# A change to a kernel

A Trainium2 kernel in raw Bass. Each change is traced through the code before it is run; then its result is given, and at the end why.

## The inputs

From the reference program:

~~~python
D_MODEL = 2048
BATCH = 1
SEQ = 256
DEPTH = 1
N_META = 16
CHUNK = 64
HG_CHUNK = 16
LEAD_PAD = CHUNK - N_META
EPS = 1e-6
NEG = -1e30
LB_FLOOR = 1e-30
HG_HEADS = 4
HG_KDIM = 128
HG_VDIM = 128
HG_KEY = HG_HEADS * HG_KDIM
HG_WIDTH = HG_HEADS * HG_VDIM
ML_HEADS = 4
ML_QK = 64
ML_V = 128
ML_QK_W = ML_HEADS * ML_QK
ML_WIDTH = ML_HEADS * ML_V
GATE_CAP = 15.0
SSM_HEADS = 16
SSM_HEADDIM = 64
SSM_WIDTH = SSM_HEADS * SSM_HEADDIM
SSM_STATE = 128
SSM_GROUPS = 4
SSM_BC = SSM_GROUPS * SSM_STATE
CONV_W = 4
CONV_CH = SSM_WIDTH + 2 * SSM_BC
D_MIX = HG_WIDTH + ML_WIDTH + SSM_WIDTH
IN_SPLITS = (HG_KEY, HG_KEY, HG_WIDTH, HG_WIDTH,
             ML_QK_W, ML_QK_W, ML_WIDTH, ML_WIDTH, ML_HEADS, ML_HEADS,
             SSM_WIDTH, CONV_CH, SSM_HEADS)
D_IN = sum(IN_SPLITS)
N_GROUPS_MOE = 4
EXPERTS_PER_GROUP = 8
N_EXPERTS = N_GROUPS_MOE * EXPERTS_PER_GROUP
TOP_K = 2
D_EXPERT = 512
MOE_BLOCK = 128
kernel_name = 'hymba_hgrn2_mlstm_ssd_hmoe'
~~~

The reference program's inputs, by name, type and shape:

~~~text
x: float32 [1, 256, 2048]
meta_tokens: float32 [16, 2048]
hg_lb_logits: float32 [1, 512]
norm_mix_w: float32 [1, 2048]
w_in: float32 [1, 2048, 6680]
hg_norm_w: float32 [1, 512]
ml_b_i: float32 [1, 4]
ml_b_f: float32 [1, 4]
ml_norm_w: float32 [1, 512]
ssm_conv_w: float32 [1, 4, 2048]
ssm_conv_b: float32 [1, 2048]
ssm_dt_bias: float32 [1, 16]
ssm_a_log: float32 [1, 16]
ssm_d: float32 [1, 16]
ssm_norm_w: float32 [1, 1024]
w_out: float32 [1, 2048, 2048]
norm_ffn_w: float32 [1, 2048]
moe_w_group: float32 [1, 2048, 4]
moe_b_group: float32 [1, 4]
moe_w_router: float32 [1, 4, 2048, 8]
moe_b_router: float32 [1, 4, 8]
moe_w1: float32 [1, 32, 2048, 512]
moe_w3: float32 [1, 32, 2048, 512]
moe_w2: float32 [1, 32, 512, 2048]
final_norm_w: float32 [2048]
~~~

## The kernel

This version passes the check below. Parts that the changes do not touch are left out, as marked.

~~~python
import numpy as np
import concourse.bass as bass
from concourse import mybir
from contextlib import ExitStack
class Steps:
    def __init__(self, eng, sem):
        self.eng, self.sem, self.n, self.reg, self.per = eng, sem, 0, None, 0
    def link(self, ins):
        ins.then_inc(self.sem, 1)
        self.n += 1
        self.eng.wait_ge(self.sem, self.n if self.reg is None else self.reg * self.per + self.n)
    def enter(self, reg, per):
        self.reg, self.per, self.before = reg, per, self.n
# ... lines 14 to 17 left out
def hymba_moe_layer(nc, x, meta_tokens, hg_lb_logits, norm_mix_w, w_in, hg_norm_w, ml_b_i, ml_b_f,
# ... lines 19 to 27 left out
    P = 128
    D = x.shape[2]
    NM = meta_tokens.shape[0]
    SEQ = x.shape[1]
    T = NM + SEQ
    KD = D // P
    TT = [(t, min(P, T - t)) for t in range(0, T, P)]
    NT = len(TT)
    TL = TT[-1][1]
    EPS = 1e-6
    HGH, MLH, SSH, SSG = 4, ml_b_i.shape[1], ssm_d.shape[1], 4
# ... lines 39 to 44 left out
    NA = SEQ // P
    CAP = 32
    QR = P // CAP
# ... lines 48 to 54 left out
    IG0 = 32
    NFD = MLH + SSH
    Z0, X0, B0, C0 = 0, 8, 16, 20
    HQ, HF, HV, HG_, MQ, MK, MV, MO = 24, 28, 32, 36, 40, 42, 44, 48
    NP_ = 52
    MIXED = [HG_ + i for i in range(4)] + [MO + i for i in range(4)] + [Z0 + i for i in range(8)]
# ... lines 61 to 66 stand in the diff
    SLOT = 4096
    NSLOT = 6
    WS0, WS1, WD = 272, 144, TL
    PW_ = WS0 + WS1 + WD
    ctx = ExitStack()
    with ctx:
        def sb(name, shape, dt=f32):
            return ctx.enter_context(nc.sbuf_tensor(name, shape, dt))
        def sem(name):
            return ctx.enter_context(nc.semaphore(name))
        RING = NSLOT * SLOT
        big = sb("big", [P, RING + 2 * KD * T + NP_ * T])
        ring = big[:, 0:RING]
        uT = big[:, RING:RING + KD * T].rearrange("p (k t) -> p k t", t=T)
        hT = big[:, RING + KD * T:RING + 2 * KD * T].rearrange("p (k t) -> p k t", t=T)
        pflat = big[:, RING + 2 * KD * T:RING + (2 * KD + NP_) * T]
        proj = pflat.rearrange("p (a t) -> p a t", t=T)
        def slot(j):
# ... lines 85 to 97 stand in the diff
        cumT = EPb[:, 0:4 * T].rearrange("p (h t) -> p h t", h=4)
        CBr = scr(4 * PW_)
# ... lines 100 to 107 left out
        mden = PHb[:, 4 * T:5 * T]
# ... lines 109 to 114 left out
        ident = sb("ident", [P, P])
        ones = sb("ones", [P, T])
        before = sb("before", [P, P])
# ... lines 118 to 120 left out
        par_rows = CBr[:, 0:P]
        lb_rows = CBr[:, P:2 * P]
        epsc = sb("epsc", [P, 1])
        fss = sb("fss", [P, NA, 4])
# ... lines 125 to 139 stand in the diff
        gZ = sb("gZ", [NFD, T])
        gQ = hv[0:NFD, 1, 0:T]
        gL = hv[0:MLH, 2, 0:T]
        gG = sb("gG", [MLH, T])
        colc = sb("colc", [P, NT, 2 * NFD + MLH])
        pb = [ctx.enter_context(nc.psum_tensor(f"bank{i}", [P, 512], f32)) for i in range(8)]
# ... lines 146 to 181 left out
        selq = sb("selq", [P, CAP])
        cnt = sb("cnt", [P, NE])
        ss2 = sb("ss2", [P, NA, 4])
        rs2 = sb("rs2", [P, NA])
        ssum = sb("ssum", [P, NA])
        spare = sb("spare", [P, 2])
# ... lines 188 to 197 stand in the diff
            "rs2 iotas gmax pairs ranks gmax_e ov_ready gatew_in f_done out_sem "
            "par_in routerw_in in_a in_b in_ev pool_steps "
            "ident_ready consts act_steps conv_done params_zeroed rms_ready gate_cols_in lb_diff lb_exp "
            "alog_exp gf_ready gcols_ready li_ready fd_x fd_tanh fd_e em_t em_exp in_tile conv_acc "
            "xv_T xv_ev e_ready e_exp sq_ready sum_ready rs_ready ssm_gated hsig hg_gate hlin hln z_gate "
            "hv_T hv_ev lv_d lv_e ml_e ml_exp ml_o ml_abs ml_h mo_gate hg_done "
# ... lines 204 to 214 stand in the diff
        L = ro(NA * LG).rearrange("p (a c) -> p a c", a=NA)
        rt_ex = ro(NA * 5).rearrange("p (a c) -> p a c", a=NA)
# ... lines 217 to 287 left out
        def further_passes(V, step, i0):
# ... lines 289 to 295 left out
            for i in range(i0, NOV, AHEAD):
                step.link(V.scalar_tensor_tensor(S_, O_, float(i), F_, ALU.is_equal, ALU.mult))
                for q, src in enumerate((io_c, io_b)):
                    step.link(V.scalar_tensor_tensor(Sj, S_, 1.0, src[:, :], ALU.mult, ALU.mult,
                                                     accum_out=ovf[:, q, i:i + 1]))
# ... lines 301 to 311 left out
            return moe_w2[0, e, :, :].rearrange("(p h k) d -> p h (k d)", p=P, h=2)[:, h, :]
        def columns(w, c):
# ... lines 314 to 331 stand in the diff
                    for g in range(GRP):
                        sp.dma_start(wr[:, :, GRP + g * EPG:GRP + (g + 1) * EPG],
                                     moe_w_router[0, g].rearrange("(k p) e -> p k e", p=P)).then_inc(s["routerw_in"], 16)
                if c >= 2:
                    sp.wait_ge(s["in_tile"], 2 * c - 2)
                w, col = (w_in, COLS[2 * c]) if 2 * c < NIN else (w_out, P * (2 * c - NIN))
                sp.dma_start(wchunk(c % 2), columns(w, col)).then_inc((s["in_a"], s["in_b"])[c % 2], 16)
                if 2 * c == NIN + 2:
                    sp.wait_ge(s["norm_done"], 1)
# ... lines 341 to 343 left out
            sp.wait_ge(s["in_tile"], NIN + NOUT - 2)
            sp.dma_start(eslot(2)[:, 0:SLOT], rows_of(0, 0)).then_inc(m_in[2], 16)
            sp.wait_ge(s["in_tile"], NIN + NOUT)
            sp.dma_start(eslot(2)[:, SLOT:ESLOT], rows_of(0, 1)).then_inc(half_in, 16)
# ... lines 348 to 381 left out
        def _(pool):
# ... lines 383 to 386 left out
            V.affine_select(out=ident[:, :], in_=ident[:, :], compare_op=ALU.not_equal, fill=1.0, base=0,
                            pattern=[[-1, P]], channel_multiplier=1).then_inc(s["ident_ready"], 1)
# ... lines 389 to 395 stand in the diff
                V.affine_select(out=mcaus[:, c:c + n], in_=mcaus[:, c:c + n], compare_op=ALU.is_ge, fill=0.0,
                                base=0, pattern=[[1, n]], channel_multiplier=-1)
# ... lines 398 to 404 left out
            last.then_inc(s["consts"], 1)
            V.iota(io_e[:, :], pattern=[[1, NE]], base=0, channel_multiplier=0, allow_small_or_imprecise_dtypes=True)
            V.iota(io_r[:, :], pattern=[[1, NB * CAP]], base=0, channel_multiplier=0,
                   allow_small_or_imprecise_dtypes=True)
# ... lines 409 to 422 stand in the diff
                    pool.wait_ge(s["t_ev"], NA * g + a + 1)
                    V.tensor_tensor(u2[:, a, :].rearrange("t (c p) -> t c p", p=P)[:, :, 32 * g:32 * (g + 1)],
# ... lines 425 to 435 left out
        @block.scalar
# ... lines 437 to 445 stand in the diff
                        (par_rows[PW:PW + 64, :], ssm_conv_w[0].rearrange("j (r c) -> (j r) c", c=P)),
                        (par_rows[PB:PB + 16, :], ssm_conv_b[0].rearrange("(r c) -> r c", c=P)),
# ... lines 448 to 450 left out
                        (brow[:, GRP:GRP + NE], moe_b_router[0].rearrange("g e -> (g e)").partition_broadcast(P))]
            for dst, src in par_dmas:
# ... lines 453 to 466 stand in the diff
            act.wait_ge(s["lb_diff"], 1)
# ... lines 468 to 476 stand in the diff
            act.wait_ge(s["fd_x"], 2)
            step.link(V.activation(gQ[:, :], gX[:, :], ACT.Abs))
# ... lines 479 to 491 stand in the diff
            def level_exp(l):
                act.wait_ge(s["lv_d"], l + 1)
                n = LWID[l]
                V.activation(W[l % 2][:, :, 0:n], W[l % 2][:, :, 0:n], ACT.Exp).then_inc(s["lv_e"], 1)
            def v_out(c):
                a, n = c % 3, TT[c % 3][1]
                act.wait_ge(s["hv_T"], c + 1)
                V.activation((hv, mv)[c // 3][0:n, a, :], pb[(7, 7, 7, 4, 5, 4)[c]][0:n, :],
                             ACT.Copy).then_inc(s["hv_ev"], 1)
            def x_out(m):
# ... lines 502 to 504 left out
                V.activation(xv[0:n, a, part * 512:(part + 1) * 512], pb[4 + m % 4][0:n, :],
                             ACT.Copy).then_inc(s["xv_ev"], 1)
            def pair_exp(p):
                act.wait_ge(s["e_ready"], p + 1)
                V.activation(E2[:, :, 0:WS0 + WS1], E2[:, :, 0:WS0 + WS1], ACT.Exp)
                V.activation(E2[0:TL, :, WS0 + WS1:PW_], E2[0:TL, :, WS0 + WS1:PW_],
                             ACT.Exp).then_inc(s["e_exp"], 1)
            def gate_exp(h):
                act.wait_ge(s["ml_e"], h + 1)
                V.activation(E2[:, h % 2, 0:WS0 + WS1], E2[:, h % 2, 0:WS0 + WS1], ACT.Exp, scale=-1.0)
                V.activation(E2[0:TL, h % 2, WS0 + WS1:PW_], E2[0:TL, h % 2, WS0 + WS1:PW_], ACT.Exp,
                             scale=-1.0).then_inc(s["ml_exp"], 1)
            def den_abs(h):
                act.wait_ge(s["ml_o"], h + 1)
                V.activation(mden[:, :], pb[7][:, 0:T], ACT.Abs).then_inc(s["ml_abs"], 1)
            def squares(made, count, src, sq):
                act.wait_ge(made, count)
                V.activation(sq, src, ACT.Square).then_inc(s["sq_ready"], 1)
            def inverse_rms(no, tiles, rs):
                for g in range(4):
                    act.wait_ge(s["sum_ready"], 4 * no + g + 1)
                    last = V.activation(rs[:, g, :], pb[4 + g][:, 0:T], ACT.Ln, scale=1.0 / (P * tiles),
# ... lines 527 to 545 stand in the diff
            for u in range(12, 28):
                tile_out(u)
# ... lines 548 to 602 left out
            for g in range(4):
# ... lines 604 to 607 left out
                for a in range(NA):
                    act.wait_ge(s["t_ps"], NA * g + a + 1)
                    V.activation((xs, hs1)[a], pb[5 + a][:, :], ACT.Square,
                                 accum_out=ss2[:, a, g:g + 1]).then_inc(s["ss_sq"], 1)
# ... lines 612 to 661 left out
            def square(j):
                a, d = j // 4, j % 4
                act.wait_ge(s["y_acc"], count * 8 + (8 * (NE - 1) + j + 1))
                V.activation(fsq[:, a, d * 512:(d + 1) * 512], h2[:, a, d * 512:(d + 1) * 512], ACT.Square,
                             accum_out=fss[:, a, d:d + 1]).then_inc(s["f_sq"], 1)
            def root(a):
                act.wait_ge(s["f_sum"], a + 1)
                V.activation(frs[:, a:a + 1], frs[:, a:a + 1], ACT.Sqrt, scale=1.0 / D, bias=epsc[:, 0:1]).then_inc(
# ... lines 670 to 678 left out
            for q in range(2):
                V.activation(fout[:, 0, q * 1024:(q + 1) * 1024], fout[:, 0, q * 1024:(q + 1) * 1024], ACT.Copy,
                             scale=frs[:, 0:1]).then_inc(s["f_act"], 1)
        @block.vector
        def _(dve):
# ... lines 684 to 709 stand in the diff
            step.link(V.tensor_tensor(lb4[:, 0, :], lb4[:, 1, :], lb4[:, 2, :], ALU.mult))
# ... lines 711 to 717 left out
            V.tensor_scalar(gcols[:, 1:2], gcols[:, 1:2], -1.0, None, ALU.mult)
# ... lines 719 to 725 stand in the diff
            step.link(V.tensor_scalar(gA[:, :], gQ[:, :], 2.0, None, ALU.add))
            step.link(V.reciprocal(gZ[:, :], gA[:, :]))
# ... lines 728 to 740 left out
            V.tensor_tensor(gZ[0:MLH, :], gG[:, :], gX[0:MLH, :], ALU.add).then_inc(s["em_t"], 1)
            dve.wait_ge(s["em_exp"], 1)
            V.tensor_scalar(gZ[0:MLH, :], gZ[0:MLH, :], 1e37, None, ALU.min).then_inc(s["g_rows"], 1)
# ... lines 744 to 780 left out
            def level_scale(l):
                dve.wait_ge(s["lv_e"], l + 1)
                wl, wr_ = halves(W[l % 2], l)
                kl, _ = halves(proj[:, HF:HF + 4, :], l)
                _, qr = halves(proj[:, HQ:HQ + 4, :], l)
                V.tensor_tensor(wl, wl, kl, ALU.mult)
                V.tensor_tensor(wr_, wr_, qr, ALU.mult).then_inc(s["lv_w"], 1)
            def level_store(l):
# ... lines 789 to 812 left out
                last.then_inc(s["lv_ev"], 1)
            def head_copy(h):
# ... lines 815 to 827 stand in the diff
                dve.wait_ge(s["e_exp"], p + 1)
                if p:
                    dve.wait_ge(s["y_ready"], p)
# ... lines 831 to 836 left out
                last.then_inc(s["pt_ready"], 1)
            def ssm_out(c):
                dve.wait_ge(s["y_ready"], c + 1)
                V.scalar_tensor_tensor(proj[:, X0 + c, :], proj[:, X0 + c, :], dcol[:, c:c + 1],
                                       pb[6 + c % 2][:, 0:T], ALU.mult, ALU.add).then_inc(s["y_ev"], 1)
            def gate_decay(h):
                if h < 2:
                    dve.wait_ge(s["pt_ready"], SSH // 2)
                else:
# ... lines 846 to 852 stand in the diff
                dve.wait_ge(s["ml_exp"], h + 1)
                dve.wait_ge(s["ml_ps"], h + 1)
# ... lines 855 to 861 left out
                                mcaus[:, 0:WS0 + WS1], ALU.mult)
# ... lines 863 to 871 stand in the diff
                dve.wait_ge(s["rs_ready"], no + 1)
# ... lines 873 to 884 left out
            dve.wait_ge(s["in_ev"], 4 + AT[HQ] + 4)
            V.tensor_scalar(proj[:, HQ:HQ + 4, :], proj[:, HQ:HQ + 4, :], float(P) ** -0.5, None,
                            ALU.mult).then_inc(s["hlin_q"], 1)
# ... lines 888 to 908 left out
            for g in range(SSG):
                dve.wait_ge(s["cb_ready"], g + 1)
# ... lines 911 to 913 left out
            last.then_inc(s["cb_ev"], 1)
            dve.wait_ge(s["cb_ev"], 1)
            for p in range(SSH // 2):
                ssm_decay(p)
                if p:
# ... lines 919 to 924 stand in the diff
            for h in range(HGH):
                last = V.tensor_tensor(proj[:, HG_ + h, :], proj[:, HG_ + h, :], proj[:, HQ + h, :], ALU.mult)
            last.then_inc(s["hg_gated"], 1)
# ... lines 928 to 935 left out
            dve.wait_ge(s["y_ev"], SSH // 2)
# ... lines 937 to 955 left out
                dve.wait_ge(s["in_tile"], NIN + u + 1)
                V.tensor_tensor(hT[:, u, NM:T], hT[:, u, NM:T], pb[u % 4][:, 0:SEQ], ALU.add).then_inc(s["in_ev"], 1)
# ... lines 958 to 1068 left out
        def _(pe):
            V = nc.tensor
            def product(outs, pairs, start=True, stop=True):
                n = len(pairs)
                for j, (a, b) in enumerate(pairs):
# ... lines 1074 to 1106 stand in the diff
                last = None
# ... lines 1108 to 1111 left out
            def by_token(dst_bank, tile0, tiles, a):
                t, n = TT[a]
# ... lines 1114 to 1122 stand in the diff
                    last = V.matmul(out_[:, t:t + n], v(a, r), scores(r, c, n), start=j == 0, stop=j == NT - 1)
                return last
# ... lines 1125 to 1127 left out
                by_token(pb[(7, 7, 7, 4, 5, 4)[c]], (HV, MV)[c // 3], 4, c % 3).then_inc(s["hv_T"], 1)
            def level(l):
# ... lines 1130 to 1136 stand in the diff
                b = 4
                ks = proj[:, HF:HF + 4, :] if l < 0 else W[l % 2]
# ... lines 1139 to 1155 left out
                last.then_inc(s["lvd_ps"] if l < 0 else s["lv_ps"], 1)
            def head_out(h):
                if h < 2:
                    pe.wait_ge(s["lv_ev"], NLEV + 1)
                    pe.wait_ge(s["hv_ev"], NT)
                else:
                    pe.wait_ge(s["ho_ev"], h - 1)
                causal(pb[4 + h % 2], lambda a, r: hv[0:r, a, h * P:(h + 1) * P],
                       lambda r, c, n: PHs[0:r, h, c:c + n]).then_inc(s["ho_ps"], 1)
            def norm_sums(no, sq, tiles):
                pe.wait_ge(s["sq_ready"], no + 1)
                for g in range(4):
                    product(pb[4 + g][:, 0:T],
                            [(ones[:, 0:P], sq[:, g * tiles + j, :]) for j in range(tiles)]).then_inc(s["sum_ready"], 1)
            def x_by_token(m):
# ... lines 1171 to 1181 stand in the diff
                    pe.wait_ge(s["y_ev"], p - 1)
                bank = pb[6 + p % 2]
# ... lines 1184 to 1189 left out
                last.then_inc(s["y_ready"], 1)
            def gate_products(h):
                if h >= 2:
# ... lines 1193 to 1199 stand in the diff
                    last = V.matmul(pb[4 + h % 2][0:r, c:c + n], proj[q:q + 64, MK + h // 2, TT[a][0]:TT[a][0] + r],
                                    proj[q:q + 64, MQ + h // 2, t:t + n], start=True, stop=True)
                last.then_inc(s["ml_ps"], 1)
            def gate_sums(h):
                pe.wait_ge(s["ml_pt"], h + 1)
                if h:
                    pe.wait_ge(s["ml_h"], h)
                else:
                    pe.wait_ge(s["y_ev"], SSH // 2)
                causal(pb[6], lambda a, r: mv[0:r, a, h * P:(h + 1) * P],
# ... lines 1210 to 1217 stand in the diff
                V.transpose(pb[6][0:n, 64 * a + NFD:64 * a + 2 * NFD], gA[:, t:t + n], ident[0:NFD, 0:NFD])
# ... lines 1219 to 1234 stand in the diff
                tile(u)
                if u < 15:
                    if u == 12:
                        pe.wait_ge(s["in_ev"], 4 + 12)
# ... lines 1239 to 1247 left out
                if u == 25:
                    pe.wait_ge(s["ho_ev"], HGH)
# ... lines 1250 to 1258 left out
            for u in range(28, 40):
                tile(u)
                if u == 28:
                    pe.wait_ge(s["xv_ev"], 2 * NT)
                    pe.wait_ge(s["conv_done"], 16)
                    for g in range(SSG):
                        for c, a, t, n in SC:
                            r = TT[a][1]
# ... lines 1267 to 1281 stand in the diff
            for u in range(40, 52):
                tile(u)
# ... lines 1284 to 1323 left out
                mixed(u, range(4, 8)).then_inc(s["in_tile"], 1)
# ... lines 1325 to 1327 left out
                mixed(u, (0, 1, 2, 3, 8, 9, 10, 11, 12, 13, 14, 15, 4, 5, 6, 7)).then_inc(s["in_tile"], 1)
# ... lines 1329 to 1467 left out
~~~

## The check

Each version is built for the chip and then run in the instruction-level simulator with its race detector on. The run must end, and the outputs must be finite and agree with the reference within bounds. A version can fail by a data race, a semaphore race, a deadlock, NaN or inf, wrong values, a read of memory that it has not written, or a refusal by the build. The simulator fills memory that was never written with NaN and refuses most reads of bytes that still belong to an earlier tile.

## Change 1, to the kernel above

~~~diff
--- before.py
+++ after.py
@@ -61,6 +61,8 @@
     ORDER = [(HF, 4), (HQ, 4), (HV, 4), (X0, 8), (B0, 4), (C0, 4), (MQ, 2), (MK, 2), (MV, 4), (HG_, 4), (Z0, 8), (MO, 4)]
     TILES = [t0 + i for t0, n in ORDER for i in range(n)]
     COLS = [C_Z + P * t if t < HQ else P * (t - HQ) for t in TILES]
+    FROM = [NM if t in range(Z0, Z0 + 8) or t in range(HQ, HQ + 4) or t in range(HG_, HG_ + 4)
+            or t in range(MQ, MQ + 2) or t in range(MO, MO + 4) else 0 for t in range(NP_)]
     AT = {t0: sum(m for _, m in ORDER[:i]) for i, (t0, n) in enumerate(ORDER)}
     NIN, NOUT = NP_, KD
     PM, PF, PH_, PL, PS, PW, PB = 0, 16, 32, 36, 40, 48, 112
@@ -85,13 +87,21 @@
             return ring[:, j * SLOT:(j + 1) * SLOT]
         def wchunk(j):
             return slot(j).rearrange("p (k c) -> p k c", k=KD)
-        xin = ring[:, 4 * SLOT:4 * SLOT + NT * D].rearrange("p (a d) -> p a d", a=NT)
+        xin = ring[:, 4 * SLOT:4 * SLOT + NA * D].rearrange("p (a d) -> p a d", a=NA)
+        MC = P // NM
+        xmeta = ring[:, 5 * SLOT:5 * SLOT + D // MC]
+        vT = proj[:, 8:8 + KD, :]
         at = [2 * SLOT]
         def scr(n):
             at[0] += n
             assert at[0] <= NSLOT * SLOT
             return ring[:, at[0] - n:at[0]]
-        rows_sb = scr(2 * MLH * T).rearrange("p (r t) -> p r t", t=T)
+        rowsA = scr(2 * MLH * T)
+        rowsB = scr(2 * T)
+        ssm_rows = [v.rearrange("p (r t) -> p r t", t=T)
+                    for v in (rowsA[:, 0:2 * T], rowsA[:, 2 * T:4 * T], rowsB)]
+        gate_rows = rowsA[:, MLH * T:2 * MLH * T].rearrange("p (r t) -> p r t", t=T)
+        floor_rows = rowsA[:, 0:MLH * T].rearrange("p (r t) -> p r t", t=T)
         EPb = scr(4 * PW_)
         E2 = EPb[:, 0:2 * PW_].rearrange("p (a c) -> p a c", a=2)
         P2 = EPb[:, 2 * PW_:4 * PW_].rearrange("p (a c) -> p a c", a=2)
@@ -125,15 +135,18 @@
         frs = sb("frs", [P, NA])
         par = sb("par", [P, P + 4])
         lb4 = sb("lb4", [P, 4, 4])
-        wg = sb("wg", [P, KD, IG0 + MLH])
+        wg = sb("wg", [P, KD, 32])
+        gsel = sb("gsel", [P, IG0 + MLH])
         wr = sb("wr", [P, KD, 36])
         brow = sb("brow", [P, 36])
         dB = sb("dB", [P, SSH])
         dcol = sb("dcol", [P, SSH // 2])
         gcols = sb("gcols", [NFD, 4])
-        ss3 = sb("ss3", [P, NT])
-        rs3 = sb("rs3", [P, NT])
-        dg = EPb[:, 0:NT * P].rearrange("p (a c) -> p a c", a=NT)
+        ss3 = sb("ss3", [P, NA + 1])
+        dg = EPb[:, 0:NA * P].rearrange("p (a c) -> p a c", a=NA)
+        dgm = EPb[:, NA * P:NA * P + NM]
+        sel16 = EPb[:, NA * P + NM:NA * P + 2 * NM]
+        gpart = EPb[:, 3 * P:3 * P + T]
         Rb = sb("Rb", [P, T])
         gX = sb("gX", [NFD, T])
         gA = hv[0:NFD, 0, 0:T]
@@ -188,10 +201,11 @@
         ov_e = sb("ov_e", [P, NOV], i32)
         ov_b = sb("ov_b", [P, NOV], i32)
         ov_n = sb("ov_n", [P, 1], i32)
+        rows_d = nc.dram_tensor("gate_rows", (SSH + 2 * MLH, T), f32, kind="Internal").ap()
         LH = LV + [P, 2 * P]
         NLEV = len(LH)
         LWID = [T if h <= 8 or h == 2 * P else 2 * P for h in LH]
-        PAR_DMAS = 11
+        PAR_DMAS = 10
         HEADS_AT = [[e for e in range(SSH) if 3 + e * 12 // SSH == u] for u in range(16)]
         LEVELS_AT = [[-1, 0], [1, 2], [3, 4], [5, 6], [7, 8]]
         s = {n: sem(n) for n in (
@@ -204,11 +218,13 @@
             "nw_in wr_ready t_ps t_ev u2_ev ss_sq fw_in oh_ready wo_ready xs_ps xs_ev xT_ps xT_ev "
             "h1_ps h3_ps h1_ev h3_ev hT_ps silu_ev hT_ready wt_ev y_ps ys_ev cb_ps y_acc "
             "f_sq f_g f_rs f_act f_sum f_rms ss_sum rms2 "
-            "dve_steps x_T x_ev par_T par_ev diag_ready R_ready uT_ready g_rows g_col g_colev "
-            "cb_ready cb_ev bc_ready y_ready pt_ready y_ev lv_ps lv_w lvd_ps lv_ev ho_ps ho_ev "
-            "ml_ps ml_pt norm_done lg_ready row_ps row_ev hlin_q hg_gated z_done"
+            "mix_in mix_T mix_ev v_ev sums_in selq_ready gate_part gate_sb first_ev rows_scaled dve_steps x_T x_ev par_T par_ev diag_ready R_ready uT_ready g_rows g_col g_colev "
+            "cb_ready cb_ev rows_out gate_rows_in floor_rows_in y_ready pt_ready y_ev lv_ps lv_w lvd_ps lv_ev ho_ps ho_ev "
+            "ml_ps ml_pt norm_done lg_ready hlin_q hg_gated z_done"
         ).split()}
-        X_IN = [(sem(f"tokens_in{a}"), 2 if a == 0 else 1) for a in range(NT)]
+        X_IN = [sem(f"tokens_in{a}") for a in range(NA)]
+        meta_in = sem("meta_in")
+        ssm_rows_in = [sem(f"ssm_rows_in{j}") for j in range(3)]
         m_in = [sem(f"expert_in{j}") for j in range(4)]
         half_in = sem("second_half_in")
         LG = GRP + NE
@@ -314,18 +330,16 @@
             return w[0, :, bass.ds(c, CH)].rearrange("(k p) c -> p k c", p=P)
         @block.sync
         def _(sp):
-            sp.dma_start(xin[0:NM, 0, :], meta_tokens[:, :]).then_inc(X_IN[0][0], 16)
-            sp.dma_start(xin[NM:P, 0, :], x[0, 0:P - NM, :]).then_inc(X_IN[0][0], 16)
-            sp.dma_start(xin[:, 1, :], x[0, P - NM:2 * P - NM, :]).then_inc(X_IN[1][0], 16)
-            sp.dma_start(xin[0:TL, 2, :], x[0, 2 * P - NM:SEQ, :]).then_inc(X_IN[2][0], 16)
-            sp.dma_start(wg[:, :, IG0:IG0 + MLH],
+            for a in range(NA):
+                sp.dma_start(xin[:, a, :], x[0, a * P:(a + 1) * P, :]).then_inc(X_IN[a], 16)
+            sp.dma_start(wchunk(0), columns(w_in, COLS[0])).then_inc(s["in_a"], 16)
+            sp.dma_start(wg[:, :, NFD:NFD + MLH],
                          w_in[0, :, C_IF:C_IF + MLH].rearrange("(k p) c -> p k c", p=P)).then_inc(s["gatew_in"], 16)
             sp.dma_start(wg[:, :, 0:MLH],
                          w_in[0, :, C_IF + MLH:C_Z].rearrange("(k p) c -> p k c", p=P)).then_inc(s["gatew_in"], 16)
             sp.dma_start(wg[:, :, MLH:NFD],
                          w_in[0, :, C_DT:C_DT + SSH].rearrange("(k p) c -> p k c", p=P)).then_inc(s["gatew_in"], 16)
-            sp.wait_ge(s["par_in"], PAR_DMAS * 16)
-            for c in range((NIN + NOUT) // 2):
+            for c in range(1, (NIN + NOUT) // 2):
                 if c == 12:
                     sp.dma_start(wr[:, :, 0:GRP],
                                  moe_w_group[0].rearrange("(k p) g -> p k g", p=P)).then_inc(s["routerw_in"], 16)
@@ -389,7 +403,17 @@
             V.memset(mcaus[:, :], 1.0)
             V.memset(mlev[:, :, :], 0.0)
             V.memset(before[:, :], 1.0)
-            step.link(V.memset(wg[:, :, NFD:IG0], 0.0))
+            for t0, n in ((HQ, 4), (MQ, 2), (HG_, 4), (Z0, 8), (MO, 4)):
+                V.memset(proj[:, t0:t0 + n, 0:NM], 0.0)
+            V.memset(gsel[:, :], 0.0)
+            pool.wait_ge(s["ident_ready"], 1)
+            step.link(V.tensor_tensor(selq[:, :], ident[:, 0:CAP], ident[:, CAP:2 * CAP], ALU.add))
+            for q in range(2, QR):
+                step.link(V.tensor_tensor(selq[:, :], selq[:, :], ident[:, q * CAP:(q + 1) * CAP], ALU.add))
+            V.tensor_copy(gsel[:, 0:NFD], selq[:, 0:NFD])
+            V.tensor_copy(gsel[:, IG0:IG0 + MLH], selq[:, NFD:NFD + MLH])
+            V.tensor_tensor(sel16, selq[:, 0:NM], selq[:, NM:2 * NM], ALU.add).then_inc(s["selq_ready"], 1)
+            step.link(V.memset(wg[:, :, NFD + MLH:32], 0.0))
             V.affine_select(out=before[:, :], in_=before[:, :], compare_op=ALU.is_gt, fill=0.0, base=0,
                             pattern=[[1, P]], channel_multiplier=-1)
             for c, n in ((0, P), (WS0, P), (WS0 + WS1, TL)):
@@ -409,14 +433,23 @@
             V.iota(io_c[:, :], pattern=[[0, NB - 1], [1, NE]], base=0, channel_multiplier=0,
                    allow_small_or_imprecise_dtypes=True)
             V.iota(io_b[:, :], pattern=[[CAP, NB - 1], [0, NE]], base=CAP, channel_multiplier=0,
-                   allow_small_or_imprecise_dtypes=True)
-            pool.wait_ge(s["ident_ready"], 1)
-            step.link(V.tensor_tensor(selq[:, :], ident[:, 0:CAP], ident[:, CAP:2 * CAP], ALU.add))
-            for q in range(2, QR):
-                last = V.tensor_tensor(selq[:, :], selq[:, :], ident[:, q * CAP:(q + 1) * CAP], ALU.add)
-                if q < QR - 1:
-                    step.link(last)
-            last.then_inc(s["iotas"], 1)
+                   allow_small_or_imprecise_dtypes=True).then_inc(s["iotas"], 1)
+            pool.wait_ge(s["g_rows"], 1)
+            pool.dma_start(rows_d[0:SSH, :], gX[MLH:NFD, :]).then_inc(s["rows_out"], 16)
+            pool.dma_start(rows_d[SSH:SSH + MLH, :], gG[:, :]).then_inc(s["rows_out"], 16)
+            pool.dma_start(rows_d[SSH + MLH:SSH + 2 * MLH, :], gZ[0:MLH, :]).then_inc(s["rows_out"], 16)
+            pool.wait_ge(s["rows_out"], 48)
+            def spread_rows(dst, r0, n):
+                return pool.dma_start(dst.rearrange("p r t -> p (r t)"),
+                                      rows_d[r0:r0 + n, :].rearrange("r t -> (r t)").partition_broadcast(P))
+            for p in range(SSH // 2):
+                if p >= 3:
+                    pool.wait_ge(s["e_ready"], p - 2)
+                spread_rows(ssm_rows[p % 3], 2 * p, 2).then_inc(ssm_rows_in[p % 3], 16)
+                if p == 2:
+                    spread_rows(gate_rows, SSH, MLH).then_inc(s["gate_rows_in"], 16)
+            pool.wait_ge(s["e_ready"], SSH // 2)
+            spread_rows(floor_rows, SSH + MLH, MLH).then_inc(s["floor_rows_in"], 16)
             pool.wait_ge(s["nw_in"], 16)
             for g in range(4):
                 for a in range(NA):
@@ -437,9 +470,12 @@
         def _(act):
             V = nc.scalar
             step = Steps(act, s["act_steps"])
-            act.sem_inc(s["in_ev"], 4)
-            par_dmas = [(par_rows[PM:PM + 16, :], norm_mix_w[0].rearrange("(r c) -> r c", c=P)),
-                        (par_rows[PF:PF + 16, :], norm_ffn_w[0].rearrange("(r c) -> r c", c=P)),
+            act.sem_inc(s["in_ev"], 6)
+            act.dma_start(par_rows[PM:PM + 16, :], norm_mix_w[0].rearrange("(r c) -> r c", c=P)).then_inc(s["mix_in"], 16)
+            for c in range(MC):
+                act.dma_start(xmeta[NM * c:NM * (c + 1), :],
+                              meta_tokens[:, c * (D // MC):(c + 1) * (D // MC)]).then_inc(meta_in, 16)
+            par_dmas = [(par_rows[PF:PF + 16, :], norm_ffn_w[0].rearrange("(r c) -> r c", c=P)),
                         (par_rows[PH_:PH_ + 4, :], hg_norm_w[0].rearrange("(r c) -> r c", c=P)),
                         (par_rows[PL:PL + 4, :], ml_norm_w[0].rearrange("(r c) -> r c", c=P)),
                         (par_rows[PS:PS + 8, :], ssm_norm_w[0].rearrange("(r c) -> r c", c=P)),
@@ -453,14 +489,32 @@
                 act.dma_start(dst, src).then_inc(s["par_in"], 16)
             assert len(par_dmas) == PAR_DMAS
             act.wait_ge(s["params_zeroed"], 1)
-            junk = uT[:, 0:8, :].rearrange("p k t -> p (k t)")[:, 0:D]
-            for a, (_, n) in enumerate(TT):
-                act.wait_ge(X_IN[a][0], 16 * X_IN[a][1])
-                if a:
-                    act.wait_ge(s["act_steps"], step.n)
-                step.link(V.activation(junk[0:n, :], xin[0:n, a, :], ACT.Square, accum_out=ss3[0:n, a:a + 1]))
-            step.link(V.activation(rs3[:, :], ss3[:, :], ACT.Ln, scale=1.0 / D, bias=epsc[:, 0:1]))
-            V.activation(rs3[:, :], rs3[:, :], ACT.Exp, scale=-0.5).then_inc(s["rms_ready"], 1)
+            V.activation(spare[:, 0:1], epsc[:, :], ACT.Ln)
+            def row_squares(a):
+                src = xin[:, a, :] if a < NA else xmeta
+                act.wait_ge(X_IN[a] if a < NA else meta_in, 16 if a < NA else 16 * MC)
+                junk = big[:, RING + a * D:RING + a * D + (D if a < NA else D // MC)]
+                V.activation(junk, src, ACT.Square, accum_out=ss3[:, a:a + 1]).then_inc(s["sums_in"], 1)
+            def token_rows(i):
+                a, g = i // 4, i % 4
+                act.wait_ge(s["v_ev"], i + 1)
+                V.activation(hT[:, 4 * g:4 * g + 4, NM + a * P:NM + (a + 1) * P],
+                             pb[i % 4][:, :].rearrange("p (k t) -> p k t", k=4), ACT.Copy).then_inc(s["x_ev"], 1)
+            row_squares(0)
+            for i in range(4):
+                token_rows(i)
+            row_squares(1)
+            row_squares(2)
+            for i in range(4, 8):
+                token_rows(i)
+            act.wait_ge(s["v_ev"], 10)
+            for h in range(2):
+                last = V.activation(hT[:, :, :].rearrange("p (c h) t -> p h c t", h=2)[:, h, :, 0:NM],
+                                    pb[4][:, h * P:(h + 1) * P].rearrange("p (c t) -> p c t", c=MC), ACT.Copy)
+            last.then_inc(s["x_ev"], 1)
+            act.wait_ge(s["R_ready"], 1)
+            step.link(V.activation(Rb[:, :], pb[6][:, 0:T], ACT.Ln, scale=1.0 / D, bias=epsc[:, 0:1]))
+            V.activation(Rb[:, :], Rb[:, :], ACT.Exp, scale=-0.5).then_inc(s["rms_ready"], 1)
             for dst, src in ((gcols[0:MLH, 0:1], ml_b_f), (gcols[MLH:NFD, 0:1], ssm_dt_bias),
                              (gcols[MLH:NFD, 1:2], ssm_a_log), (gcols[0:MLH, 2:3], ml_b_i)):
                 act.dma_start(dst, src[0].rearrange("(r c) -> r c", c=1)).then_inc(s["gate_cols_in"], 16)
@@ -468,9 +522,15 @@
             V.activation(lb4[:, 1, :], lb4[:, 0, :], ACT.Exp).then_inc(s["lb_exp"], 1)
             act.wait_ge(s["gate_cols_in"], 64)
             V.activation(gcols[:, 1:2], gcols[:, 1:2], ACT.Exp).then_inc(s["alog_exp"], 1)
+            def tile_out(u, func=ACT.Copy):
+                act.wait_ge(s["in_tile"], u + 1)
+                V.activation(proj[:, TILES[u], FROM[TILES[u]]:T], pb[u % 4][:, FROM[TILES[u]]:T], func).then_inc(s["in_ev"], 1)
+            act.wait_ge(s["gate_part"], 1)
+            V.activation(gpart, pb[5][:, 0:T], ACT.Copy).then_inc(s["gate_sb"], 1)
+            tile_out(2)
             act.wait_ge(s["gf_ready"], 1)
             act.wait_ge(s["gcols_ready"], 1)
-            V.activation(gL[:, :], pb[5][IG0:IG0 + MLH, 0:T], ACT.Tanh, scale=1.0 / 15, bias=gcols[0:MLH, 2:3]).then_inc(
+            V.activation(gL[:, :], pb[6][IG0:IG0 + MLH, 0:T], ACT.Tanh, scale=1.0 / 15, bias=gcols[0:MLH, 2:3]).then_inc(
                 s["li_ready"], 1)
             act.wait_ge(s["fd_x"], 1)
             V.activation(gX[0:MLH, :], gX[0:MLH, :], ACT.Tanh, scale=1.0 / 15).then_inc(s["fd_tanh"], 1)
@@ -479,13 +539,6 @@
             V.activation(gQ[:, :], gQ[:, :], ACT.Exp, scale=-1.0).then_inc(s["fd_e"], 1)
             act.wait_ge(s["em_t"], 1)
             V.activation(gZ[0:MLH, :], gZ[0:MLH, :], ACT.Exp, scale=-1.0).then_inc(s["em_exp"], 1)
-            def tile_out(u, func=ACT.Copy):
-                act.wait_ge(s["in_tile"], u + 1)
-                V.activation(proj[:, TILES[u], :], pb[u % 4][:, 0:T], func).then_inc(s["in_ev"], 1)
-            def rows_out(q):
-                for h in range(MLH):
-                    act.wait_ge(s["row_ps"], MLH * q + h + 1)
-                    V.activation(rows_sb[:, MLH * q + h, :], pb[4 + h][:, 0:T], ACT.Copy).then_inc(s["row_ev"], 1)
             def conv_out(t):
                 act.wait_ge(s["conv_acc"], t + 1)
                 V.activation(proj[:, X0 + t, :], conv[t % 4], ACT.Silu).then_inc(s["conv_done"], 1)
@@ -527,19 +580,17 @@
                                         bias=epsc[:, 0:1])
                 step.link(last)
                 V.activation(rs[:, :, :], rs[:, :, :], ACT.Exp, scale=-0.5).then_inc(s["rs_ready"], 1)
-            for u in range(4):
-                tile_out(u)
+            tile_out(3)
             act.wait_ge(s["in_ev"], 4 + 4)
+            act.wait_ge(s["first_ev"], 2)
             V.activation(W[0][:, :, :], proj[:, HF:HF + 4, :], ACT.Sigmoid).then_inc(s["hsig"], 1)
             V.activation(proj[:, HF:HF + 4, :], proj[:, HF:HF + 4, :], ACT.Sigmoid, scale=-1.0).then_inc(s["hsig"], 1)
             tile_out(4)
             tile_out(5)
-            rows_out(0)
             act.wait_ge(s["hlin"], 1)
             V.activation(W[0][:, :, :], W[0][:, :, :], ACT.Ln).then_inc(s["hln"], 1)
             tile_out(6)
             tile_out(7)
-            rows_out(1)
             for u in range(8, 12):
                 tile_out(u)
             level_exp(0)
@@ -684,26 +735,40 @@
             V = nc.vector
             step = Steps(dve, s["dve_steps"])
             V.memset(epsc[:, :], EPS)
-            V.memset(ss3[:, :], 1.0)
             V.memset(gcols[:, :], 0.0).then_inc(s["params_zeroed"], 1)
-            for k in range(KD):
-                dve.wait_ge(s["x_T"], k + 1)
-                V.tensor_copy(hT[:, k, :], pb[k % 4][:, 0:T]).then_inc(s["x_ev"], 1)
+            dve.wait_ge(s["mix_T"], 1)
+            V.tensor_copy(par[:, PM:PM + KD], pb[5][:, 0:KD]).then_inc(s["mix_ev"], 1)
+            dve.wait_ge(s["mix_ev"], 1)
+            for i in range(8):
+                a, g = i // 4, i % 4
+                dve.wait_ge(s["x_T"], i + 1)
+                V.tensor_tensor(vT[:, 4 * g:4 * g + 4, NM + a * P:NM + (a + 1) * P],
+                                pb[i % 4][:, :].rearrange("p (k t) -> p k t", k=4),
+                                par[:, PM + 4 * g:PM + 4 * g + 4].unsqueeze(2).to_broadcast([P, 4, P]),
+                                ALU.mult).then_inc(s["v_ev"], 1)
+            dve.wait_ge(s["x_T"], 9)
+            for h in range(2):
+                V.tensor_tensor(vT.rearrange("p (c h) t -> p h c t", h=2)[:, h, :, 0:NM],
+                                pb[4][:, h * P:(h + 1) * P].rearrange("p (c t) -> p c t", c=MC),
+                                par[:, PM:PM + KD].rearrange("p (c h) -> p h c", h=2)[:, h, :].unsqueeze(2).to_broadcast(
+                                    [P, MC, NM]), ALU.mult).then_inc(s["v_ev"], 1)
+            dve.wait_ge(s["selq_ready"], 1)
+            dve.wait_ge(s["sums_in"], NA + 1)
+            for a in range(NA):
+                V.tensor_scalar(dg[:, a, :], ident[:, :], ss3[:, a:a + 1], None, ALU.mult)
+            V.tensor_scalar(dgm, sel16, ss3[:, NA:NA + 1], None, ALU.mult).then_inc(s["diag_ready"], 1)
             dve.wait_ge(s["par_T"], 1)
-            V.tensor_copy(par[:, :], pb[7][:, 0:P + 4]).then_inc(s["par_ev"], 1)
+            V.tensor_copy(par[:, KD:P + 4], pb[7][:, KD:P + 4]).then_inc(s["par_ev"], 1)
             dve.wait_ge(s["par_ev"], 1)
             V.tensor_tensor(lb4[:, 0, :], par[:, P:P + 4], par[:, P:P + 4], ALU.subtract).then_inc(s["lb_diff"], 1)
-            dve.wait_ge(s["ident_ready"], 1)
             dve.wait_ge(s["rms_ready"], 1)
-            for a, (_, n) in enumerate(TT):
-                last = V.tensor_scalar(dg[0:n, a, 0:n], ident[0:n, 0:n], rs3[0:n, a:a + 1], None, ALU.mult)
-            last.then_inc(s["diag_ready"], 1)
-            dve.wait_ge(s["R_ready"], 1)
-            step.link(V.tensor_copy(Rb[:, :], pb[6][:, 0:T]))
-            for k in range(KD):
-                dve.wait_ge(s["x_ev"], k + 1)
-                V.scalar_tensor_tensor(uT[:, k, :], hT[:, k, :], par[:, PM + k:PM + k + 1], Rb[:, :],
-                                       ALU.mult, ALU.mult).then_inc(s["uT_ready"], 1)
+            for g in range(4):
+                last = V.tensor_tensor(uT[:, 4 * g:4 * g + 4, :], vT[:, 4 * g:4 * g + 4, :],
+                                       Rb[:, :].unsqueeze(1).to_broadcast([P, 4, T]), ALU.mult)
+            last.then_inc(s["uT_ready"], 1)
+            for u in range(2):
+                dve.wait_ge(s["in_tile"], u + 1)
+                V.tensor_tensor(proj[:, TILES[u], :], pb[u][:, 0:T], Rb[:, :], ALU.mult).then_inc(s["first_ev"], 1)
             dve.wait_ge(s["consts"], 1)
             dve.wait_ge(s["lb_exp"], 1)
             step.link(V.reciprocal(lb4[:, 2, :], lb4[:, 1, :]))
@@ -719,7 +784,7 @@
             V.tensor_scalar(gcols[:, 2:3], gcols[:, 2:3], 1.0 / 15, None, ALU.mult).then_inc(s["gcols_ready"], 1)
             dve.wait_ge(s["gf_ready"], 1)
             dve.wait_ge(s["gcols_ready"], 1)
-            V.tensor_scalar(gX[:, :], pb[5][0:NFD, 0:T], gcols[:, 0:1], None, ALU.add).then_inc(s["fd_x"], 1)
+            V.tensor_scalar(gX[:, :], pb[6][0:NFD, 0:T], gcols[:, 0:1], None, ALU.add).then_inc(s["fd_x"], 1)
             dve.wait_ge(s["fd_tanh"], 1)
             V.tensor_scalar(gX[0:MLH, :], gX[0:MLH, :], -15.0, None, ALU.mult).then_inc(s["fd_x"], 1)
             dve.wait_ge(s["fd_e"], 1)
@@ -815,13 +880,13 @@
                 dve.wait_ge(s["ho_ps"], h + 1)
                 V.tensor_copy(proj[:, HQ + h, :], pb[4 + h % 2][:, 0:T]).then_inc(s["ho_ev"], 1)
             def ssm_decay(p):
-                dve.wait_ge(s["bc_ready"], 2 * p + 2)
+                dve.wait_ge(ssm_rows_in[p % 3], 16 * (p // 3 + 1))
                 if p:
                     dve.wait_ge(s["pt_ready"], p)
                 for e in (2 * p, 2 * p + 1):
                     for c, a, t, n in SC:
                         r = TT[a][1]
-                        last = V.tensor_scalar(E2[0:r, e % 2, c:c + n], pb[4 + e % 2][0:r, t:t + n],
+                        last = V.tensor_scalar(E2[0:r, e % 2, c:c + n], ssm_rows[p % 3][0:r, e % 2, t:t + n],
                                                colc[0:r, a, MLH + e:MLH + e + 1], 0.0, ALU.subtract, ALU.min)
                 last.then_inc(s["e_ready"], 1)
             def ssm_scores(p):
@@ -846,7 +911,7 @@
                     dve.wait_ge(s["ml_pt"], h - 1)
                 for c, a, t, n in SC:
                     r = TT[a][1]
-                    last = V.tensor_scalar(E2[0:r, h % 2, c:c + n], rows_sb[0:r, h, t:t + n],
+                    last = V.tensor_scalar(E2[0:r, h % 2, c:c + n], gate_rows[0:r, h, t:t + n],
                                            colc[0:r, a, 2 * NFD + h:2 * NFD + h + 1], 0.0, ALU.subtract, ALU.max)
                 last.then_inc(s["ml_e"], 1)
             def gate_scores(h):
@@ -863,9 +928,11 @@
                 V.tensor_tensor(P2[0:TL, h % 2, WS0 + WS1:PW_], P2[0:TL, h % 2, WS0 + WS1:PW_],
                                 mcaus[0:TL, WS0 + WS1:PW_], ALU.mult).then_inc(s["ml_pt"], 1)
             def gate_out(h):
+                if h == 0:
+                    dve.wait_ge(s["floor_rows_in"], 16)
                 dve.wait_ge(s["ml_o"], h + 1)
                 dve.wait_ge(s["ml_abs"], h + 1)
-                step.link(V.tensor_tensor(mden[:, :], mden[:, :], rows_sb[:, MLH + h, :], ALU.max))
+                step.link(V.tensor_tensor(mden[:, :], mden[:, :], floor_rows[:, h, :], ALU.max))
                 step.link(V.reciprocal(mden[:, :], mden[:, :]))
                 V.tensor_tensor(mlo[:, h, :], mden[:, :], pb[6][:, 0:T], ALU.mult).then_inc(s["ml_h"], 1)
             def group_norm(no, v, rs, groups, tiles, pcol):
@@ -919,6 +986,7 @@
                     ssm_out(p - 1)
                 ssm_scores(p)
             ssm_out(SSH // 2 - 1)
+            dve.wait_ge(s["gate_rows_in"], 16)
             gate_decay(0)
             gate_decay(1)
             dve.wait_ge(s["hg_gate"], 1)
@@ -1074,33 +1142,44 @@
                     last = V.matmul(outs, a, b, start=start and j == 0, stop=stop and j == n - 1)
                 return last
             pe.wait_ge(s["ident_ready"], 1)
-            for landed, dmas in X_IN:
-                pe.wait_ge(landed, 16 * dmas)
-            for k in range(KD):
-                if k >= 4:
-                    pe.wait_ge(s["x_ev"], k - 3)
-                for a, (t, n) in enumerate(TT):
-                    last = V.transpose(pb[k % 4][:, t:t + n], xin[0:n, a, k * P:(k + 1) * P], ident[0:n, 0:n])
+            pe.wait_ge(s["mix_in"], 16)
+            V.transpose(pb[5][:, 0:KD], par_rows[0:KD, :], ident[0:KD, 0:KD]).then_inc(s["mix_T"], 1)
+            for i in range(8):
+                a, g = i // 4, i % 4
+                if g == 0:
+                    pe.wait_ge(X_IN[a], 16)
+                if i >= 4:
+                    pe.wait_ge(s["x_ev"], i - 3)
+                for j in range(4):
+                    last = V.transpose(pb[i % 4][:, j * P:(j + 1) * P], xin[:, a, (4 * g + j) * P:(4 * g + j + 1) * P],
+                                       ident[:, :])
                 last.then_inc(s["x_T"], 1)
+            pe.wait_ge(meta_in, 16 * MC)
+            for h in range(2):
+                last = V.transpose(pb[4][:, h * P:(h + 1) * P], xmeta[:, h * P:(h + 1) * P], ident[:, :])
+            last.then_inc(s["x_T"], 1)
+            pe.wait_ge(s["diag_ready"], 1)
+            V.matmul(pb[6][:, 0:NM], ones[:, 0:P], dgm, start=True, stop=True)
+            for a in range(NA):
+                last = V.matmul(pb[6][:, NM + a * P:NM + (a + 1) * P], ones[:, 0:P], dg[:, a, :], start=True, stop=True)
+            last.then_inc(s["R_ready"], 1)
             pe.wait_ge(s["par_in"], PAR_DMAS * 16)
             V.transpose(pb[7][:, 0:P], par_rows[:, :], ident[:, :])
             V.transpose(pb[7][:, P:P + 4], lb_rows[0:4, :], ident[0:4, 0:4]).then_inc(s["par_T"], 1)
-            pe.wait_ge(s["diag_ready"], 1)
-            for a, (t, n) in enumerate(TT):
-                last = V.matmul(pb[6][:, t:t + n], ones[0:n, 0:P], dg[0:n, a, 0:n], start=True, stop=True)
-            last.then_inc(s["R_ready"], 1)
-            pe.wait_ge(s["consts"], 1)
-            pe.wait_ge(s["gatew_in"], 48)
-            for k in range(KD):
-                pe.wait_ge(s["uT_ready"], k + 1)
-                last = V.matmul(pb[5][0:IG0 + MLH, 0:T], wg[:, k, :], uT[:, k, :], start=k == 0, stop=k == KD - 1)
-            last.then_inc(s["gf_ready"], 1)
             def tile(u):
-                c = u // 2
+                c, f = u // 2, FROM[TILES[u]]
                 if u % 2 == 0:
                     pe.wait_ge((s["in_a"], s["in_b"])[c % 2], 16 * (c // 2 + 1))
+                if u in (4, 5):
+                    pe.wait_ge(s["first_ev"], u - 3)
                 pe.wait_ge(s["in_ev"], u + 1)
-                product(pb[u % 4][:, 0:T], [(wchunk(c % 2)[:, k, u % 2 * P:(u % 2 + 1) * P], uT[:, k, :])
+                if u < 2:
+                    pe.wait_ge(s["v_ev"], 10)
+                    pe.wait_ge(s["x_ev"], 5 + u)
+                if u == 2:
+                    pe.wait_ge(s["uT_ready"], 1)
+                src = vT if u < 2 else uT
+                product(pb[u % 4][:, f:T], [(wchunk(c % 2)[:, k, u % 2 * P:(u % 2 + 1) * P], src[:, k, f:T])
                                             for k in range(KD)]).then_inc(s["in_tile"], 1)
             def mixed(u, ks):
                 c = u // 2
@@ -1114,9 +1193,6 @@
                 for j in range(tiles):
                     last = V.transpose(dst_bank[0:n, j * P:(j + 1) * P], proj[:, tile0 + j, t:t + n], ident[:, :])
                 return last
-            def row(bank, r, rows, src):
-                return V.matmul(bank[:, 0:T], ident[0:rows, r:r + 1].to_broadcast([rows, P]), src[0:rows, :],
-                                start=True, stop=True)
             def causal(out_, v, scores):
                 for j, (c, a, t, n) in enumerate(SC):
                     r = TT[a][1]
@@ -1130,7 +1206,6 @@
                 if l < 0:
                     pe.wait_ge(s["hlin"], 1)
                     pe.wait_ge(s["hlin_q"], 1)
-                    pe.wait_ge(s["row_ev"], 2 * MLH)
                 else:
                     pe.wait_ge(s["lv_w"], l + 1)
                     pe.wait_ge(s["lv_ev"], l + 1)
@@ -1171,11 +1246,6 @@
                 if m >= 4:
                     pe.wait_ge(s["xv_ev"], m - 3)
                 by_token(pb[4 + m % 4], X0 + 4 * (m % 2), 4, m // 2).then_inc(s["xv_T"], 1)
-            def ssm_rows(p):
-                if p:
-                    pe.wait_ge(s["e_ready"], p)
-                for e in (2 * p, 2 * p + 1):
-                    row(pb[4 + e % 2], MLH + e, NFD, gX).then_inc(s["bc_ready"], 1)
             def ssm_pair(p):
                 pe.wait_ge(s["pt_ready"], p + 1)
                 if p >= 2:
@@ -1193,7 +1263,6 @@
                     pe.wait_ge(s["ml_pt"], h - 1)
                 else:
                     pe.wait_ge(s["hv_ev"], 2 * NT)
-                    pe.wait_ge(s["e_ready"], SSH // 2)
                 q = 64 * (h % 2)
                 for c, a, t, n in SC:
                     r = TT[a][1]
@@ -1210,8 +1279,23 @@
                        lambda r, c, n: P2[0:r, h % 2, c:c + n])
                 causal(pb[7], lambda a, r: ones[0:r, 0:P],
                        lambda r, c, n: P2[0:r, h % 2, c:c + n]).then_inc(s["ml_o"], 1)
-            for u in range(4):
+            for u in range(3):
                 tile(u)
+                if u == 1:
+                    pe.wait_ge(s["uT_ready"], 1)
+                    pe.wait_ge(s["gatew_in"], 48)
+                    pe.wait_ge(s["consts"], 1)
+                    for j in range(4):
+                        for g in range(4):
+                            last = V.matmul(pb[5][32 * g:32 * (g + 1), 0:T], wg[:, 4 * g + j, :], uT[:, 4 * g + j, :],
+                                            start=j == 0, stop=j == 3)
+                    last.then_inc(s["gate_part"], 1)
+            pe.wait_ge(s["gate_sb"], 1)
+            pe.wait_ge(s["rms_ready"], 1)
+            V.matmul(pb[6][0:IG0 + MLH, 0:T], gsel[:, :], gpart, start=True, stop=True).then_inc(s["gf_ready"], 1)
+            tile(3)
+            tile(4)
+            tile(5)
             pe.wait_ge(s["g_rows"], 1)
             for a, (t, n) in enumerate(TT):
                 V.transpose(pb[6][0:n, 64 * a:64 * a + NFD], gX[:, t:t + n], ident[0:NFD, 0:NFD])
@@ -1219,16 +1303,9 @@
                 last = V.transpose(pb[6][0:n, 64 * a + 2 * NFD:64 * a + 2 * NFD + MLH], gL[:, t:t + n],
                                    ident[0:MLH, 0:MLH])
             last.then_inc(s["g_col"], 1)
-            tile(4)
-            tile(5)
             pe.wait_ge(s["g_colev"], 1)
-            for h in range(MLH):
-                row(pb[4 + h], h, MLH, gG).then_inc(s["row_ps"], 1)
             tile(6)
             tile(7)
-            for h in range(MLH):
-                pe.wait_ge(s["row_ev"], h + 1)
-                row(pb[4 + h], h, MLH, gZ).then_inc(s["row_ps"], 1)
             for u in range(8, 12):
                 tile(u)
             for u in range(12, 28):
@@ -1267,15 +1344,9 @@
                             last = V.matmul(pb[4 + g][0:r, c:c + n], proj[:, B0 + g, TT[a][0]:TT[a][0] + r],
                                             proj[:, C0 + g, t:t + n], start=True, stop=True)
                         last.then_inc(s["cb_ready"], 1)
-                if u == 29:
-                    pe.wait_ge(s["cb_ev"], 1)
-                    ssm_rows(0)
                 if 30 <= u < 38:
-                    if u < 37:
-                        ssm_rows(u - 29)
                     ssm_pair(u - 30)
                 if u == 38:
-                    pe.wait_ge(s["e_ready"], SSH // 2)
                     v_by_token(3)
                     v_by_token(4)
             v_by_token(5)
~~~

### Trace

**Step 1. The diff, hunk by hunk.**
- `FROM`: per-tile start column, 16 or 0.
- Ring: `xin` with 2 rows, `xmeta`, `vT` over `proj` 8..23; `rows_sb` becomes `rowsA`, `rowsB` and views.
- SBUF tensors: `wg` 32 wide, new `gsel`; `ss3`, `dg`, `dgm`, `sel16`, `gpart`.
- DRAM `rows_d`; `PAR_DMAS` 10; semaphores added and removed.
- SP: x loads, early chunk 0, gate weights, no `par_in` wait.
- Pool: `proj` memsets, `selq` moved, `gsel`, `sel16`; row spreading by DMA.
- ACT: credit 6, meta DMAs, squares, half of the evacuation, `Rb`, `gpart`.
- DVE: `vT`, `dg`, `uT`, tiles 0 and 1; `ssm_rows`, `gate_rows`, `floor_rows`.
- PE: new transposes, tiles 0 and 1 on `vT`, gates split by quadrant, rows removed.

**Step 2. Layout.** T=272, NA=2, KD=16, MC=8. `xin` is ring 16384..20479; `xmeta` is 20480..20735, no overlap. Scratch: `rowsA` 8192..10367, `rowsB` ..10911, `EPb` ..12639, `CBr` ..14367. `par_rows` therefore stays below `xin`. Later `scr` calls are left out, so the asserted total cannot be formed; growth is 544 columns. SBUF tensors shrink: `wg` −64, `gsel` +36, `rs3` −3. Inside `EPb`: `dg` 0..255, `dgm` 256..271, `sel16` 272..287, `gpart` 384..655, all disjoint.

**Step 3. Does the meta packing land in the right places?** DMA c puts `meta_tokens[:, 256c:256c+256]` on partitions 16c..16c+15. Transposing half h gives column 16c+t with feature 256c+128h+d, that is k=2c+h. The target `"p (c h) t -> p h c t"` uses k=2c+h, and `par` is split the same way. The c=0, c=3 and c=7 cases agree. `meta_in` is waited at 128 for eight DMAs, the full count.

**Step 4. Sums of squares.** Three `row_squares` write `ss3[:, a]` on all 128 partitions, so the removed memset is not missed. Junk ranges end at 4096+256=4352=KD·T, inside `uT`. `selq[p,c]` is 1 for p%32=c after q=2,3; `sel16` is then p%16=t. `ones` times `dgm` sums the eight parts of a token. `pb[6]` gets columns 0..15, 16..143, 144..271, each with start; the PSUM page says start clears bits, not data, so the three pieces stand. Where `ones` is filled is left out; PE's old read of it rested on `ident_ready` through `diag_ready`, and `selq_ready` lies later on the same Pool stream.

**Step 5. Banks 0..3 between PE, DVE and ACT.** DVE reads bank i, increments `v_ev`; ACT `token_rows(i)` waits `v_ev` i+1, reads, increments `x_ev`; PE waits `x_ev` i−3 for i≥4. For i=4, `x_ev`≥1 frees bank 0. For i=7, `x_ev`≥4 frees bank 3. Meta bank 4: ACT waits `v_ev` 10, after both DVE halves. So the two readers never meet in a bank.

**Step 6. Can the start-up wait in a ring?** PE needs `mix_in`, gives `mix_T`; DVE gives `mix_ev`, then `v_ev`; ACT needs X_IN[0], then `v_ev` 1..4, then squares 1 and 2, then 5..8. DVE `diag_ready` needs `sums_in` 3 and `selq_ready`; neither waits on DVE beyond `v_ev` 4. PE gives R; `par_T` follows; DVE `lb_diff`, then `rms_ready`, which ACT gives after `R_ready` alone. `uT_ready` comes next. PE tiles 0 and 1 need only `in_a`, `v_ev` 10 and `x_ev` 5, 6. No cycle.

**Step 7. Tile credits.** ACT adds 6 to `in_ev`. Tile 2 and 3 pass on credit; their banks were last read under `x_ev` 7 and 8, which `uT_ready` implies through `rms_ready`. Tiles 4 and 5 reuse banks 0 and 1: `first_ev` 1 and 2. Tile 6 needs 7 = 6 + `tile_out(2)`. Tile u needs 6+(u−5), the eviction of u−4. `hlin_q` waits 12 = 6 + tiles 2..7. ACT's sigmoid waits `in_ev` 8 and also `first_ev` 2. The counts hold.

**Step 8. `vT` lifetime.** DVE's `uT` products read `vT` written by DVE; `rms_ready` goes through ACT's `v_ev` 10, so those writes have completed. Tiles 0 and 1 write `proj` 28 and 29, outside 8..23. Tile 12 first overwrites X0, long after PE passed `uT_ready` and finished tile 1. `Rb` multiplies after the matmul per token, which commutes with the sum over features.

**Step 9. Gates.** `pb[5][32g:32g+32]` takes four accumulations interleaved, j outer. Would one start erase another group? The PSUM page's zero region is bank by written quadrant, and M=32 fills one quadrant, so no. `wg` columns 24..31 are zeroed and ordered by `consts`; 0..23 by `gatew_in` 48. `gsel` maps 0..19 to themselves and 20..23 to 32..35. `gpart` reaches PE under `gate_sb`; bank 6 is free under `rms_ready`. DVE reads partitions 0..19 and ACT 32..35: different quadrants, which the page permits. The later transposes into bank 6 wait `g_rows`, behind `fd_tanh` on ACT, after the `gL` read.

**Step 10. Pool chain.** `step.link` separates each `selq` addition; `gsel` copies follow the memset with completed steps between. `sel16` reads finished `selq`. `iotas` now sits on `io_b`, after `selq`.

**Step 11. Rows through DRAM.** Pool waits `g_rows`, writes 16+4+4 rows, waits 48, the full count of all three, as the DMA page requires. Pairs: p=0,1,2 go to three views; p=3 waits `e_ready` 1, p=7 waits 5, freeing the view of p−3. DVE waits 16·(p//3+1): 16, 32 at p=3, 48 at p=7; one DMA per semaphore is in flight. `gate_rows` is `rowsA` 1088..2175, clear of the pair views. `floor_rows` overlaps views 0 and 1 but waits `e_ready` 8. DVE waits both semaphores before reading.

**Step 12. Waits that left with the removed PE blocks.** `cb_ev` at u=29 protected banks 4, 5; now `ssm_pair` waits `pt_ready`, which DVE gives after its own `cb_ev` wait. `v_by_token(3)` follows `ssm_pair(7)`. `gate_products(0)` keeps `hv_ev` 6. `level(-1)` lost `row_ev`, but banks 5, 6, 7 were drained under `gate_sb`, `g_colev` and `uT_ready`, bank 4 under `rms_ready`.

**Step 13. Zeroed meta columns.** HQ, MQ, HG, Z, MO get columns 0..15 zeroed by Pool before `consts`; ACT sees them ordered through `gf_ready`. Do zero queries make NaN? `mden` becomes the floor, capped at 1e37 and positive with gates capped at 15 over 16 tokens; the norms over HQ and `mlo` take Ln of eps. Outputs use columns 16 and up only, as `hT[:, u, NM:T]` shows.

**Step 14. Weighing.** No fault was found on the printed lines. Remaining doubts are the unseen scratch total and leftover uses of removed names in omitted lines. The riskiest new access is the reuse of `ssm_rows` views by Pool's DMA, closed by `pool.wait_ge(s["e_ready"], p - 2)`. The forecast is a pass.

Verdict before the run: it passes the check (chance of passing: 85 in 100).

### Result

The version passed the check. It also gave the right result on a Trainium2 chip.

## Why change 1 passed

A near version failed with a data race:

~~~text
RaceCondition: Single-core race (core 0)
WRITE(big) without proper synchronization with prior op WRITE(big) which is Pool instruction #12, but this WRITE is only synchronized with Pool instructions through #4.
Prior Instruction I-310 :  PL Memset out=[dt.float32@big_set+39808:[[47424, 128], [272, 4], [1, 16]]] mode=Const constant=0 
Current Instruction I-471 : ACT Activation wait:S[tokens_in0]>=16 out=[dt.float32@big_set+39808:[[47424, 128], [1, 2048]], dt.float32@ss3_set:[[3, 128], [1, 1]]] in=[dt.float32@big_set+16384:[[47424, 128], [1, 2048]], 0, 1, 0] func=ActivationFunctionType.Square  update:S[sums_in]++1
~~~

From that version to this one:

~~~diff
--- before.py
+++ after.py
@@ -494,5 +494,5 @@
                 src = xin[:, a, :] if a < NA else xmeta
                 act.wait_ge(X_IN[a] if a < NA else meta_in, 16 if a < NA else 16 * MC)
-                junk = pflat[:, 24 * T + a * D:24 * T + a * D + (D if a < NA else D // MC)]
+                junk = big[:, RING + a * D:RING + a * D + (D if a < NA else D // MC)]
                 V.activation(junk, src, ACT.Square, accum_out=ss3[:, a:a + 1]).then_inc(s["sums_in"], 1)
             def token_rows(i):
~~~

The easiest place to break is the throwaway output of `row_squares`. Pool now zeroes columns 0..15 of the HQ, MQ, HG, Z and MO tiles of `proj`, and ACT runs its squares early, with no wait on those memsets.

This version puts the junk at `big[:, RING + a * D:...]`. The three ranges fill offsets 0..4351 of `uT`, which Pool does not write in the printed lines. The next printed writer of `uT` is DVE's product with `Rb`, and DVE first passes `dve.wait_ge(s["sums_in"], NA + 1)`, the count of all three squares, and then `rms_ready`.

The near version used `pflat[:, 24 * T + a * D:...]`. With `pflat` at 33280, row 0 starts at 33280 + 6528 = 39808, the first column of HQ. The message names exactly this pair: Memset I-310 at 39808 with steps `[272, 4], [1, 16]`, and Activation I-471 writing 2048 columns from there, whose own printed wait is only `tokens_in0`. Row 1 would likewise cover the HG zeros (not run).

The rule is in the message: a second write to the same bytes by another engine must be synchronized with the first. The skill page on the architecture agrees that engines run in parallel unless a semaphore orders them. Had the squares landed last, `FROM` would leave them in the HQ meta columns (not run).

The trace in hindsight. Step 6's "after R_ready alone" is too narrow: ACT's stream also waits `v_ev` 10 before `R_ready`, as step 8 itself uses; no cycle follows. Its "need only" for tiles 0 and 1 also omits `in_ev` 1 and 2, which ACT's credit of 6 meets. Step 4 decided the real risk only halfway: it placed the junk "inside `uT`" (4352 columns, correct) but tested neither Pool's memsets nor the DVE write ordered by `sums_in`. Step 14 ranked the `ssm_rows` views riskiest instead. Steps 4 (fill of `ones`), 9 (`consts`) and 13 (size of the floor) leaned on left-out lines or a guess; the passing run settles the first two for the simulator, and on these inputs no NaN arose. The scratch total of step 2 is settled by the build.

To carry over. When a change adds early memsets of part of a buffer, check every throwaway output against those bytes, and name the semaphore that orders it with both the earlier and the next writer.
